# A change to a kernel

A Trainium2 kernel in Tile for eight cores. Each change is traced through the code before it is run; then its result is given, and at the end why.

## The inputs

From the reference program:

~~~python
D_MODEL = 1024
BATCH = 1
SEQ = 256
DEPTH = 2
GRID_W = 64
CTX_LEN = 256
LN_EPS = 1e-5
HEAD_DIM = 64
N_HEADS_A = D_MODEL // (2 * HEAD_DIM)
V_DIM = 2 * HEAD_DIM
QK_W = N_HEADS_A * 2 * HEAD_DIM
V_W = N_HEADS_A * V_DIM
ATTN_OUT = V_W
ATTN_SCALE = HEAD_DIM ** -0.5
Q_BLOCK = 128
ROPE_BASE = 10000.0
ROPE_AXIS_PAIRS = HEAD_DIM // 4
CHUNK = 128
SGU_GROUPS = 4
SGU_W = D_MODEL // 2
SGU_GC = SGU_W // SGU_GROUPS
AB_IN = 2 * QK_W + V_W + 2 * SGU_W
AB_OUT = ATTN_OUT + SGU_W
AB_SPLITS = [QK_W, 2 * QK_W, 2 * QK_W + V_W, 2 * QK_W + V_W + SGU_W]
POOL_WINDOWS = (2, 4, 8, 16)
N_POOL_GROUPS = len(POOL_WINDOWS)
POOL_W = D_MODEL
POOL_GC = POOL_W // N_POOL_GROUPS
P_HEADS = 8
N_KEYS = 128
N_EXPERTS = N_KEYS * N_KEYS
P_TOPK = 16
D_KEY = 256
D_KEY_HALF = D_KEY // 2
PEER_BLOCK = 128
kernel_name = 'hybrid_diffattn_sgu_pool_peer_trunk'
~~~

The reference program's inputs, by name, type and shape, before any split over the cores:

~~~text
x: bfloat16 [1, 256, 1024]
c: bfloat16 [1, 1024]
ctx: bfloat16 [1, 256, 1024]
c_ctx: bfloat16 [1024]
ada_w: bfloat16 [2, 1024, 6144]
ada_b: bfloat16 [2, 6144]
ln_g: bfloat16 [2, 2, 1024]
ln_b: bfloat16 [2, 2, 1024]
ab_w_in: bfloat16 [1, 1024, 4096]
ab_w_out: bfloat16 [1, 1536, 1024]
diff_lam: bfloat16 [1, 4, 64]
diff_norm_g: bfloat16 [1, 128]
sgu_ln_g: bfloat16 [1, 512]
sgu_ln_b: bfloat16 [1, 512]
sgu_w: bfloat16 [1, 4, 128, 128]
sgu_b: bfloat16 [1, 4, 128]
pool_w_in: bfloat16 [1, 1024, 1024]
pool_w_grp: bfloat16 [1, 4, 256, 256]
pool_scale: bfloat16 [1, 1024]
pool_w_out: bfloat16 [1, 1024, 1024]
peer_wq: bfloat16 [2, 1024, 2048]
peer_keys: bfloat16 [2, 8, 2, 128, 128]
peer_u: bfloat16 [2, 16384, 1024]
peer_v: bfloat16 [2, 16384, 1024]
~~~

## The kernel

This version passes the check below. Parts that the changes do not touch are left out, as marked.

~~~python
import contextlib
import math
import numpy as np
import ml_dtypes
import concourse.bass as bass
from concourse import mybir
import concourse.kernels.custom_comms.mesh as mesh
BF = mybir.dt.bfloat16
F32 = mybir.dt.float32
U16 = mybir.dt.uint16
ACT = mybir.ActivationFunctionType
ALU = mybir.AluOpType
AX = mybir.AxisListType
RG = [list(range(8))]
ALPHA = 4.0 ** 0.25
EPS = 1e-5
LAM_INIT = 0.8 - 0.6 * math.exp(0.0)
NEG = -3.0e38
LN_EXP = "natural_log_exp_and_others"
GELU = "gelu_apprx_tanh_and_others"
def input_shard_spec():
    s8 = ("core_a", "core_b", "hbm")
# ... lines 23 to 33 left out
def _consts():
    bf = ml_dtypes.bfloat16
    rows = np.repeat(np.arange(4, dtype=np.float32), 64)
    cols = np.tile(np.arange(64, dtype=np.float32), 4)
# ... lines 38 to 55 left out
    for S in range(8):
# ... lines 57 to 63 left out
    iota = np.tile(np.arange(128, dtype=np.float32), (128, 1))
    def raw(a):
        return np.ascontiguousarray(a).view(np.uint16)
# ... lines 67 to 72 left out
def kernel(tc, ins, outs):
# ... lines 74 to 76 left out
    V, T, S, G = nc.vector, nc.tensor, nc.scalar, nc.gpsimd
    with contextlib.ExitStack() as st:
        P = st.enter_context(tc.sbuf_pool(name="main", bufs=1))
        W2 = st.enter_context(tc.sbuf_pool(name="work", bufs=2))
        PU = st.enter_context(tc.psum_pool(name="psU", bufs=3))
        PV = st.enter_context(tc.psum_pool(name="psV", bufs=3))
        PT = st.enter_context(tc.psum_pool(name="psT", bufs=2))
        st.enter_context(tc.manual_schedule())
        cnt = [0]
        def nm(s):
            cnt[0] += 1
            return "%s_%d" % (s, cnt[0])
        def sb(shape, dt, name, tag=None):
            return P.tile(shape, dt, name=nm(name), tag=tag or name)
        def wk(shape, dt, tag):
            return W2.tile(shape, dt, name=nm(tag), tag=tag)
        def pu(shape, dt=F32):
            return PU.tile(shape, dt, name=nm("pu"), tag="U")
        def pv(shape, dt=F32):
            return PV.tile(shape, dt, name=nm("pv"), tag="V")
        def pt(shape, dt=BF):
            return PT.tile(shape, dt, name=nm("pt"), tag="T")
        def evac(o, i, k):
            if k % 2 == 0:
                V.tensor_copy(o, i)
            else:
                S.copy(o, i)
        hist = []
        SYNC = mybir.DependencyInfo(mybir.DependencyClass.Sync, mybir.DependencyReason.DATA)
        def ld(o, i, after=None, depth=0):
            d = nc.sync.dma_start(o, i).ins
            if after is not None:
                tc.add_manual_dep(d, after.name, SYNC, reason="paced load")
# ... lines 110 to 112 left out
            if depth:
                acc = n
                for (pd, pn) in reversed(hist):
                    acc += pn
                    if acc > (depth << 18):
                        tc.add_manual_dep(d, pd.name, SYNC, reason="paced load")
# ... lines 119 to 121 left out
        def bc(ap, n, ax):
            sh = list(ap.shape)
            sh.insert(ax, n)
            return ap.unsqueeze(ax).to_broadcast(sh)
# ... lines 126 to 148 left out
        def tcols(rows, n, name):
            p = pt([128, n])
            T.transpose(p[:], rows, ident[0:n, 0:n])
            c = sb([128, n], F32, name)
            V.tensor_copy(c[:], p[:])
            return c
        wz = sb([128, 512], BF, "wz")
        V.memset(wz[:], 0.0)
        epst = sb([128, 1], F32, "epst")
        V.memset(epst[:], EPS)
        def warm(n):
            p = pt([128, 512], F32)
            for _ in range(n):
                T.matmul(p[:], wz[:, 0:128], wz[:], start=True, stop=True)
        warm(12)
        th = sb([128, 2, 8], F32, "th")
        S.activation(th[:], craw[:], ACT.Tanh, scale=0.5)
        V.scalar_tensor_tensor(th[:], th[:], 1.0, craw[:], ALU.add, ALU.mult)
        sil = sb([128, 8, 2], BF, "sil")
        V.tensor_scalar(sil[:].rearrange("p k s -> p s k"), th[:], 0.5, None, ALU.mult)
        bA0 = tcols(brA[0:2, :], 2, "bA0")
        def ada(Aw, n, bias, ns, name, ps=None):
            pm = (ps or pv)([128, n, ns], F32)
            e = None
            for m in range(n):
                for k in range(8):
                    mm = T.matmul(pm[:, m, :], Aw[:, k, m * 128:(m + 1) * 128], sil[:, k, 0:ns], start=(k == 0), stop=(k == 7))
                    e = e or mm.ins
            src = sb([128, n, ns], F32, name + "s")
            V.tensor_tensor(src[:], pm[:], bc(bias, ns, 2), ALU.add)
            M = sb([128, 8, n * ns], F32, name)
            mesh.tile_mesh_allgather_device(tc, M[:], src[:].rearrange("p m s -> p (m s)"), "R p m -> S p R m", replica_groups=RG)
            return M[:].rearrange("p r (m s) -> p (r m) s", s=ns), e
        M0a, ev = ada(A0a, 2, bA0[:], 2, "M0a")
        win = R2[:, 3072:6144].rearrange("p (k s n) -> p k s n", k=8, s=3)
        ld(win[:, :, 1, :], wv[:, :, bass.ds(pid * 128 + 1024, 128)], after=ev)
        ld(brA[2:6, :], ins["ada_b"][0, bass.ds(pid * 512 + 2048, 512)].rearrange("(m p) -> m p", p=128), depth=5)
        ld(brA[6:12, :], ins["ada_b"][1, bass.ds(pid * 768, 768)].rearrange("(m p) -> m p", p=128), depth=5)
        cB = sb([128, 128, 16], BF, "cB", "GT")[:].rearrange("p a b -> p (a b)")[:, 0:1280].bitcast(U16)
        ld(win[:, :, 0, :], wv[:, :, bass.ds(pid * 128, 128)], depth=5)
        ld(cB[:, 0:1152], dr["cB"][:, 0:1152], depth=5)
        rot = cB[:, 0:128].bitcast(BF)
        cosT = cB[:, 128:640].bitcast(F32)
        sinT = cB[:, 640:1152].bitcast(F32)
        iota = cB[:, 1152:1280].bitcast(BF)
        sgw = sb([128, 128], BF, "sgw")
        ld(sgw[:], ins["sgu_w"][0, 0], depth=5)
        sgl = sb([128, 2, 64], BF, "sgl")
        ld(sgl[:, 0, :], ins["sgu_ln_g"][0].partition_broadcast(128), depth=5)
        ld(sgl[:, 1, :], ins["sgu_ln_b"][0].partition_broadcast(128), depth=5)
        ld(win[:, :, 2, :], wv[:, :, bass.ds(pid * 128 + 2048, 128)], depth=5)
        ld(cB[:, 1152:1280], dr["cB"][:, 1152:1280], depth=5)
        lamr = sb([128, 4, 64], BF, "lamr")
        ld(lamr[:], ins["diff_lam"][0].partition_broadcast(128), depth=5)
        A0b = R2[:, 6144:10240].rearrange("p (k n) -> p k n", k=8)
        for h in range(4):
            ld(A0b[:, h * 2:h * 2 + 2], adv[0, :, h * 2:h * 2 + 2, bass.ds(pid * 512 + 2048, 512)], depth=5)
            if h == 1:
                brB = sb([74, 128], BF, "brB")
                ld(brB[0:32, :], ins["ln_g"][:].rearrange("l s (k p) -> (l s k) p", p=128), depth=5)
                ld(brB[32:64, :], ins["ln_b"][:].rearrange("l s (k p) -> (l s k) p", p=128), depth=5)
                ld(brB[64:65, :], ins["diff_norm_g"][:], depth=5)
                ld(brB[65:66, :], ins["sgu_b"][0], depth=5)
                ld(brB[66:74, :], ins["pool_scale"][0].rearrange("(m p) -> m p", p=128), depth=5)
        uview = ins["peer_u"][:].rearrange("l (i p) d -> l p i d", p=128)
        vview = ins["peer_v"][:].rearrange("l (i p) d -> l p i d", p=128)
        R3 = sb([128, 16, 1024], BF, "R3")
        wo_ = sb([128, 128, 16], BF, "wo_")[:].rearrange("p a b -> p (a b)")
        woa = wo_[:, 0:1024]
        wob = wo_[:, 1024:2048]
        V.memset(wo_[64:128, 1024:2048], 0.0)
        xo32 = sb([32, 1024], BF, "xo32")[:]
        keys, wq = [None, None], [None, None]
        def load_q(l):
            keys[l] = sb([128, 2, 128], BF, "keys%d" % l)
            ld(keys[l][:], ins["peer_keys"][l, 0].rearrange("h k d -> k h d"), depth=5)
            wq[l] = sb([128, 8, 256], BF, "wq%d" % l, "wq")
            for h in range(2):
                ld(wq[l][:, h * 4:h * 4 + 4], ins["peer_wq"][l].rearrange("(k p) n -> p k n", p=128)[:, h * 4:h * 4 + 4], depth=5)
        ld(woa, ins["ab_w_out"][0, bass.ds(pid * 128, 128), :], depth=5)
        ld(wob[0:64], ins["ab_w_out"][0, bass.ds(pid * 64 + 1024, 64), :], depth=5)
        ld(xo32, ins["x"][0, bass.ds(pid * 32, 32), :], depth=5)
        for i in range(0, 4):
            ld(R3[:, i], uview[0, :, i], depth=5)
        A1 = R4[:, 0:6144].rearrange("p (k n) -> p k n", k=8)
        load_q(0)
        for i in range(4, 10):
            ld(R3[:, i], uview[0, :, i], depth=4)
        Wi = R4[:, 6144:14336].rearrange("p (k n) -> p k n", k=8)
        Wg = R4[:, 14336:16384].rearrange("p (g c n) -> p g c n", g=4, c=2)
        uT = [None, None]
        vS = [None, None]
        vS[0] = sb([128, 16, 1024], BF, "vS0", "R2")
        pmb = sb([48, 128], BF, "pmb")
        def load_v0(ev):
            for i in range(12, 16):
                ld(R3[:, i], uview[0, :, i], after=zi["in"] if i == 12 else None, depth=4)
            for i in range(16):
                ld(vS[0][:, i], vview[0, :, i], after=ev if i == 0 else None, depth=4)
            for h in range(4):
                ld(A1[:, h * 2:h * 2 + 2], adv[1, :, h * 2:h * 2 + 2, bass.ds(pid * 768, 768)], depth=3)
            ld(pmb[:], dr["pool"][bass.ds(pid * 48, 48), :], depth=3)
        def load_pool(b):
            for k in (range(3, 8) if b else range(3)):
                ld(Wi[:, k], ins["pool_w_in"][0, k * 128:k * 128 + 128], after=zi["gt"] if k in (0, 3) else None, depth=4)
            if b:
                for g in range(4):
                    ld(Wg[:, g], ins["pool_w_grp"][0, g].rearrange("(c p) n -> p c n", p=128), depth=4)
        fill = []
        late = []
        def F(n, eng=None, big=None):
            for _ in range(min(n, len(fill))):
                fill.pop(0)(eng, big)
        def queue_u(l, raw):
            uT[l] = sb([128, 16, 8, 128], BF, "uT_%d" % l, "uT")
            def chunk(i, eng, big):
                p = (big or pu)([128, 8, 128], BF)
                for k in range(8):
                    T.transpose(p[:, k, :], raw[:, i, k * 128:(k + 1) * 128], ident)
                if eng == "later":
                    late.append(lambda e: evac(uT[l][:, i, :, :], p[:], e))
                else:
                    evac(uT[l][:, i, :, :], p[:], i if eng is None else eng)
            fill.extend([(lambda eng, big, i=i: chunk(i, eng, big)) for i in range(16)])
        queue_u(0, R3)
        sc1 = sb([128, 8, 2], F32, "sc1")
        hx = R4[:, 10240:12288].rearrange("p (k n) -> p k n", k=8)
        hc = R4[:, 12288:14336].rearrange("p (k n) -> p k n", k=8)
        def xt(si, src, dst):
            ps_ = []
            for h in range(2):
                p = (pv if si else pu)([128, 4, 256], BF)
                for k in range(4):
                    for b in range(2):
                        T.transpose(p[:, k, b * 128:(b + 1) * 128], src[:, b, (h * 4 + k) * 128:(h * 4 + k + 1) * 128], ident)
                ps_.append(p)
            if si == 0:
                V.tensor_scalar(sc1[:], M0a[:, 8:16, :], 1.0, None, ALU.add)
            for h in range(2):
                for k in range(h * 4, h * 4 + 4):
                    if h == 0:
                        V.tensor_scalar(dst[:, k, :], ps_[h][:, k % 4, :], sc1[:, k, si:si + 1], M0a[:, k, si:si + 1], ALU.mult, ALU.add)
                    else:
                        S.activation(dst[:, k, :], ps_[h][:, k % 4, :], ACT.Identity, bias=M0a[:, k, si:si + 1], scale=sc1[:, k, si:si + 1])
        xt(0, xs, hx)
        warm(6)
        xt(1, cs, hc)
        gd_ = wk([128, 8, 256], BF, "Gd")[:].rearrange("p a b -> p (a b)")
        gA = gd_[:, 0:512].bitcast(F32).rearrange("p (b n) -> p b n", b=2)
        sst = sb([128, 2, 2], F32, "sst")
        sqj = sb([128, 128], F32, "sqj")
        pA = pv([128, 2, 128])
        for b in range(2):
            for k in range(8):
                T.matmul(pA[:, b, :], hx[:, k, b * 128:b * 128 + 128], wsg[:, k, :], start=(k == 0), stop=(k == 7))
        for b in range(2):
            S.activation(gA[:, b, 64:128], pA[:, b, 64:128], ACT.Gelu_apprx_tanh, accum_out=sst[:, b, 0:1])
            S.activation(gA[:, b, 0:64], pA[:, b, 0:64], ACT.Gelu_apprx_tanh)
            S.activation(sqj[:, 0:64], gA[:, b, 64:128], ACT.Square, accum_out=sst[:, b, 1:2])
        sall = sb([128, 8, 4], F32, "sall")
        mesh.tile_mesh_allgather_device(tc, sall[:], sst[:].rearrange("p b s -> p (b s)"), "R p m -> S p R m", replica_groups=RG)
        qk = gd_[:, 512:1024].rearrange("p (s n) -> p s n", s=2)
        kT = gd_[:, 1024:1536]
        qT = sb([128, 256], BF, "qT")
        t1 = R4[:, 14336:15360].bitcast(F32).rearrange("p (s n) -> p s n", s=2)
        t2 = R4[:, 15360:16384].bitcast(F32).rearrange("p (s n) -> p s n", s=2)
        def proj(s, src):
            p = pv([128, 256])
            for k in range(8):
                T.matmul(p[:], win[:, k, s, :], src[:, k, :], start=(k == 0), stop=(k == 7))
            return p
        def rope(s, p, o):
            prot = pt([128, 256], F32)
            T.matmul(prot[:], rot, qk[:, s], start=True, stop=True)
            V.tensor_tensor(t1[:, s], p[:], cosT, ALU.mult)
            V.tensor_tensor(t2[:, s], prot[:], sinT, ALU.mult)
            V.tensor_tensor(o, t1[:, s], t2[:, s], ALU.add)
        pk = proj(1, hx)
        V.tensor_copy(qk[:, 1], pk[:])
        pq = proj(0, hx)
        rope(1, pk, kT[:, 256:512])
        V.tensor_copy(qk[:, 0], pq[:])
        pkc = proj(1, hc)
        rope(0, pq, qT[:])
        S.copy(kT[:, 0:256], pkc[:])
        S.preload_act_table_set(LN_EXP)
        lp = sb([128, 2, 64], F32, "lp")
        G.tensor_tensor(lp[:], lamr[:, 0:4:2, :], lamr[:, 1:4:2, :], ALU.mult)
        pidg = nc.gpsimd.partition_id()
        def fold(gi, sc, sh, name):
            A = sb([128, 8], F32, name + "A")
            B = sb([128, 8], F32, name + "B")
            s1 = wk([128, 8], F32, "fs")
            G.tensor_scalar(s1[:], sc, 1.0, None, ALU.add)
            G.tensor_tensor(A[:], lng[:, gi * 8:gi * 8 + 8], s1[:], ALU.mult)
            G.tensor_tensor(B[:], lnb[:, gi * 8:gi * 8 + 8], s1[:], ALU.mult)
            G.tensor_tensor(B[:], B[:], sh, ALU.add)
            return A[:], B[:]
        aoT = sb([128, 2, 8, 16], BF, "aoT")
        asc = sb([128, 8, 512], BF, "asc", "act")
        ssq = sb([128, 2], F32, "ssq")
        rst = sb([128, 2], F32, "rst")
        Z = sb([128, 2, 2], F32, "Z")
        mx = sb([128, 4], F32, "mx")
        rz = sb([128, 2, 2], F32, "rz")
        def score(b, m):
            pS = (pv if b and m else pu)([128, 512])
            T.matmul(pS[:], qT[m * 64:m * 64 + 64, b * 128:b * 128 + 128], kT[m * 64:m * 64 + 64, :], start=True, stop=True)
            c = b * 2 + m
            yield
            V.tensor_reduce(mx[:, c:c + 1], pS[:], AX.X, ALU.max)
            V.tensor_scalar(mx[:, c:c + 1], mx[:, c:c + 1], -0.125, None, ALU.mult)
            S.activation(asc[:, c], pS[:], ACT.Exp, bias=mx[:, c:c + 1], scale=0.125, accum_out=Z[:, b, m:m + 1])
        sm = sb([128, 2, 2], F32, "sm")
        svr = sb([128, 2], F32, "svr")
        srs = sb([128, 2], F32, "srs")
        ls = sb([128, 2], F32, "ls")
        le = sb([128, 2], F32, "le")
        lam = sb([128, 1], F32, "lam")
        po = [None, None]
        o32 = sb([128, 768], F32, "o32", "zz")[:, 0:512].rearrange("p (b s n) -> p b s n", b=2, s=2)
        def tr(b, m, eng):
            c = b * 2 + m
            pT = (pu if b else pt)([128, 4, 128], BF)
            for jj in range(4):
                T.transpose(pT[:, jj, :], asc[:, c, jj * 128:(jj + 1) * 128], ident)
            aT = asc[:, 4 + c].rearrange("p (j n) -> p j n", j=4)
            if eng == 0:
                V.tensor_copy(aT, pT[:])
            else:
                S.copy(aT, pT[:])
        def pv_mm(b, m):
            c = b * 2 + m
            if m == 0:
                po[b] = pv([128, 2, 128])
            aT = asc[:, 4 + c].rearrange("p (j n) -> p j n", j=4)
            for jj in range(4):
                T.matmul(po[b][:, m, :], aT[:, jj, :], vv[:, jj, :], start=(jj == 0), stop=(jj == 3))
        def combine(b):
            V.tensor_scalar(o32[:, b, 1], po[b][:, 1, :], rz[:, b, 1:2], None, ALU.mult)
            V.scalar_tensor_tensor(o32[:, b, 0], po[b][:, 0, :], rz[:, b, 0:1], o32[:, b, 1], ALU.mult, ALU.subtract)
            S.activation(sqj[:], o32[:, b, 0], ACT.Square, accum_out=ssq[:, b:b + 1])
            S.activation(rst[:, b:b + 1], ssq[:, b:b + 1], ACT.Ln, bias=epst[:], scale=1.0 / 128)
            S.activation(rst[:, b:b + 1], rst[:, b:b + 1], ACT.Exp, scale=-0.5)
        ao = sb([128, 2, 128], BF, "ao")
        def att_ao(b):
            V.tensor_scalar(ao[:, b], o32[:, b, 0], rst[:, b:b + 1], None, ALU.mult)
        def att_t(b):
            pT = pt([128, 4, 2, 16])
            T.transpose(pT[:].rearrange("p s b t -> p (s b t)"), ao[:, b], ident)
            V.tensor_scalar(aoT[:].rearrange("p b s t -> p s b t")[:, b * 4:b * 4 + 4], pT[:], ng8[:, 0:1], None, ALU.mult)
        V.tensor_reduce(sm[:].rearrange("p b s -> p (b s)"), sall[:].rearrange("p r m -> p m r"), AX.X, ALU.add)
        V.tensor_scalar(sm[:], sm[:], 1.0 / 512, None, ALU.mult)
        V.tensor_tensor(svr[:], sm[:, :, 0], sm[:, :, 0], ALU.mult)
        V.tensor_tensor(svr[:], sm[:, :, 1], svr[:], ALU.subtract)
        S.activation(srs[:], svr[:], ACT.Ln, bias=epst[:])
        S.activation(srs[:], srs[:], ACT.Exp, scale=-0.5)
        V.tensor_reduce(ls[:], lp[:], AX.X, ALU.add)
        S.activation(le[:], ls[:], ACT.Exp)
        vbs = []
        for b in range(2):
            vl = wk([128, 64], F32, "vl")
            G.tensor_scalar(vl[:], gA[:, b, 64:128], sm[:, b, 0:1], srs[:, b:b + 1], ALU.subtract, ALU.mult)
            G.tensor_tensor(vl[:], vl[:], sgl[:, 0, :], ALU.mult)
            vb = wk([128, 64], BF, "vb")
            G.tensor_tensor(vb[:], vl[:], sgl[:, 1, :], ALU.add)
            vbs.append(vb)
        g = sb([128, 2, 64], BF, "g")
        gT = sb([128, 2, 8, 16], BF, "gT")
        G.memset(gT[64:128], 0.0)
        iotaE = sb([128, 128, 16], BF, "iotaE")
        G.tensor_copy(iotaE[:], bc(iota, 16, 2))
        aI = sb([128, 128], F32, "aI")
        G.tensor_scalar(aI[:], ident, ALPHA, None, ALU.mult)
        ones = sb([128, 128], F32, "ones")
        G.memset(ones[:], 1.0 / 1024)
        oneb = sb([128, 128], BF, "oneb")
        G.memset(oneb[:], 1.0 / 1024)
        sc = [score(b, m) for b in range(2) for m in range(2)]
        vv = gd_[:, 1536:2048].rearrange("p (s n) -> p s n", s=4)
        pvv = pv([128, 4, 128], F32)
        def pvv_mm(js):
            for j in js:
                src = hc if j < 2 else hx
                for k in range(8):
                    T.matmul(pvv[:, j, :], src[:, k, (j % 2) * 128:(j % 2) * 128 + 128], win[:, k, 2, :], start=(k == 0), stop=(k == 7))
        for c in range(3):
            next(sc[c])
        pvv_mm((0, 1, 2, 3))
        next(sc[3])
        for c in range(4):
            if c == 2:
                S.copy(vv, pvv[:])
            next(sc[c], None)
        tr(0, 0, 0)
        tr(0, 1, 0)
        V.scalar_tensor_tensor(lam[:], le[:, 0:1], LAM_INIT, le[:, 1:2], ALU.add, ALU.subtract)
        tr(1, 0, 0)
        bA = tcols(brA[:], 12, "bA")
        p = pt([128, 128])
        T.transpose(p[:], sgw[:], ident)
        sgwT = sb([128, 128], BF, "sgwT")
        V.tensor_copy(sgwT[:], p[:])
        pv_mm(0, 0)
        pv_mm(0, 1)
        for b in range(2):
            V.reciprocal(rz[:, b], Z[:, b])
            V.tensor_tensor(rz[:, b, 1:2], rz[:, b, 1:2], lam[:], ALU.mult)
        tr(1, 1, 1)
        combine(0)
        M0b_, _ = ada(A0b, 4, bA[:, 2:6], 1, "M0b", pt)
        M0b = M0b_[:, :, 0]
        bB = tcols(brB[:], 74, "bB")
        lng, lnb = bB[:, 0:32], bB[:, 32:64]
        ngc, sgb, psc = bB[:, 64:65], bB[:, 65:66], bB[:, 66:74]
        ng8 = sb([128, 1], F32, "ng8")
        V.tensor_scalar(ng8[:], ngc, 1.0 - LAM_INIT, None, ALU.mult)
        pv_mm(1, 0)
        pv_mm(1, 1)
        combine(1)
        psg = pv([128, 2, 64])
        for b in range(2):
            T.matmul(psg[:, b], sgwT[:], vbs[b][:], start=True, stop=True)
        att_ao(0)
        for b in range(2):
            V.scalar_tensor_tensor(g[:, b], psg[:, b], sgb, gA[:, b, 0:64], ALU.add, ALU.mult)
        warm(4)
        att_t(0)
        pg = pv([64, 8, 2, 16], BF)
        for b in range(2):
            T.transpose(pg[:, b * 4:b * 4 + 4].rearrange("p s b t -> p (s b t)"), g[:, b], ident)
        for b in range(2):
            S.copy(gT[0:64, b], pg[:, :, b])
        att_ao(1)
        att_t(1)
        f0 = fold(0, M0b[:, 16:24], M0b[:, 8:16], "f0")
        pf = sb([128, 2, 144, 8], BF, "pf")
        rs = sb([128, 192], BF, "rs")
        cur = {}
        def window(b, lo, n):
            v = pf[:, b]
            return bass.AP(v.tensor, v.offset + lo * 8, [list(v.ap[0]), [128, 8], [1, n * 8]])
        def exchange(i, b, stream, n):
            yr = sb([128, 8, 256], BF, "yr", "H")[:].rearrange("p r f -> p (r f)")
            o = yr[:, 0:n * 64].rearrange("p (r f) -> p r f", r=8)
            mesh.tile_mesh_alltoall_device(tc, o, i, replica_groups=RG, stream=stream)
            cur[b] = o
        def rscatter(o, i, stream):
            mesh.tile_mesh_einops_device(tc, o, i, reduce="R p S f -> S p f", op=ALU.add, replica_groups=RG, stream=stream)
        zi = {}
        def out_half(chunks, gate, b, hook, win):
            pfv = pf[:, b, 8:136].rearrange("p n k -> p k n")
            for hh in range(4):
                py = pv([128, 2, 128])
                for d2 in range(2):
                    for ci, (l, r) in enumerate(chunks):
                        T.matmul(py[:, d2, :], l(hh * 2 + d2), r, start=(ci == 0), stop=(ci == len(chunks) - 1))
                    if (hh, d2) == (2, 1):
                        hook()
                k0 = hh * 2
                if hh % 2 == 0:
                    for kk in range(2):
                        S.activation(pfv[:, k0 + kk], py[:, kk], ACT.Identity, scale=gate[:, k0 + kk:k0 + kk + 1])
                else:
                    V.tensor_tensor(pfv[:, k0:k0 + 2], py[:], bc(gate[:, k0:k0 + 2], 128, 2), ALU.mult)
            lo, n = win[b]
            if b:
                exchange(window(b, lo, n), b, b, n)
            else:
                rscatter(rs[:, 0:n * 8], window(b, lo, n), b)
        zz = sb([128, 2, 48, 8], F32, "zz")
        zc = sb([128, 48, 8], F32, "zc")
        zA = sb([128, 48, 8], F32, "zA")
        xg = sb([128, 48, 8], F32, "xg")
        ho = sb([128, 8, 32], BF, "ho")
        msb = sb([128, 48], F32, "msb")
        s2 = sb([128, 2, 48], F32, "s2")
        rsd = sb([128, 48], F32, "rsd")
        def bcv(ap, n):
            return ap.unsqueeze(1).to_broadcast([128, n, 8])
        def psum8(n, res):
            py = pv([128, n, 8], F32)
            o = py[:].rearrange("p t k -> p (t k)")
            T.matmul(o, aI[:], res.rearrange("p t k -> p (t k)"), start=True, stop=False)
            def rest(part):
                for rr in range(8):
                    e = T.matmul(o, ident, part[:, rr, :], start=False, stop=(rr == 7)).ins
                    if rr == 0:
                        zi["in"] = e
                return py[:]
            return rest
        def zsum(res, y, lo, hi):
            z = zz[:, 0, lo:hi]
            V.scalar_tensor_tensor(z, res, ALPHA, y, ALU.mult, ALU.add)
            return z
        def flush(*eng):
            for e in eng:
                if late:
                    late.pop(0)(e)
        def norm(z, lo, hi, A, B, o, mid=None):
            n = hi - lo
            zi["z"] = V.tensor_reduce(s2[:, 0, lo:hi], z, AX.X, ALU.add).ins
            sq = zz[:, 1, lo:hi].bitcast(BF)[:, :, 0:8]
            S.activation(sq, z, ACT.Square)
            p0 = pt([128, n], F32)
            T.matmul(p0[:], ones[:], s2[:, 0, lo:hi], start=True, stop=True)
            p1 = pt([128, n], F32)
            for k in range(8):
                T.matmul(p1[:], oneb[:], sq[:, :, k], start=(k == 0), stop=(k == 7))
            if mid:
                mid()
            m2 = wk([128, 48], F32, "m2")[:, 0:n]
            S.activation(m2, p0[:], ACT.Square)
            ms = msb[:, lo:hi]
            V.tensor_copy(ms, p0[:])
            V.tensor_tensor(m2, p1[:], m2, ALU.subtract)
            V.tensor_tensor(zc[:, lo:hi], z, bc(ms, 8, 2), ALU.subtract)
            S.activation(rsd[:, lo:hi], m2, ACT.Ln, bias=epst[:])
            S.activation(rsd[:, lo:hi], rsd[:, lo:hi], ACT.Exp, scale=-0.5)
            V.tensor_tensor(zA[:, lo:hi], zc[:, lo:hi], bcv(A, n), ALU.mult)
            V.tensor_tensor(zA[:, lo:hi], zA[:, lo:hi], bc(rsd[:, lo:hi], 8, 2), ALU.mult)
            return V.tensor_tensor(o, zA[:, lo:hi], bcv(B, n), ALU.add).ins
        def gather(name):
            H = sb([128, 8, 8, 32], BF, name, "H")
            mesh.tile_mesh_allgather_device(tc, H[:].rearrange("p r k t -> p r (k t)"), ho[:].rearrange("p k t -> p (k t)"), "R p f -> S p R f", replica_groups=RG, stream=2)
            return [H[:, :, :, 0:16], H[:, :, :, 16:32]]
        def residual(g, b, x, cut):
            def wide(v):
                return v.unsqueeze(1).unsqueeze(1).to_broadcast([128, 2, 16, 8])
            w = flat32(xg)
            G.tensor_tensor(w, cut(zc), wide(g), ALU.mult)
            G.tensor_tensor(w, w, cut(rsd).unsqueeze(3).to_broadcast([128, 2, 16, 8]), ALU.mult)
            G.tensor_tensor(x, w, wide(b), ALU.add)
        def flat32(x):
            return x[:, 0:32].rearrange("p (c t) k -> p c t k" if len(x.shape) == 3 else "p (c t) -> p c t", c=2)
        def own48(x):
            return x[:].rearrange("p (c t) k -> p c t k" if len(x.shape) == 3 else "p (c t) -> p c t", c=3)[:, 0:3:2]
        keysT = [None, None]
        def prep_keys(l):
            p = pt([128, 2, 128])
            for h in range(2):
                T.transpose(p[:, h, :], keys[l][:, h, :], ident)
            keysT[l] = sb([128, 2, 128], BF, "keysT%d" % l)
            V.tensor_copy(keysT[l][:], p[:])
        def out_full(gate):
            pfs = pf[:].rearrange("p b n k -> p (b n k)")[:, 0:2048].rearrange("p (s b t k) -> p s b t k", s=8, b=2, k=8)
            pfv = pfs.rearrange("p s b t k -> p k b s t")
            ys = [pv([128, 2, 256]), pv([128, 2, 256]), pv([128, 2, 256]), pu([128, 2, 256])]
            gTv = gT[:].rearrange("p b s t -> p (b s t)")
            aov = aoT[:].rearrange("p b s t -> p (b s t)")
            for d in range(8):
                T.matmul(ys[d // 2][:, d % 2], wob[:, d * 128:d * 128 + 128], gTv, start=(d % 2 == 0), stop=False)
            for d in range(8):
                T.matmul(ys[d // 2][:, d % 2], woa[:, d * 128:d * 128 + 128], aov, start=False, stop=(d % 2 == 1))
            for d2 in range(4):
                pyv = ys[d2][:].rearrange("p k (b s t) -> p k b s t", b=2, s=8)
                for dd in range(2):
                    k = d2 * 2 + dd
                    if d2 % 2 == 0:
                        S.activation(pfv[:, k], pyv[:, dd], ACT.Identity, scale=gate[:, k:k + 1])
                    else:
                        zi["pf"] = V.tensor_scalar(pfv[:, k], pyv[:, dd], gate[:, k:k + 1], None, ALU.mult).ins
            exchange(pfs.rearrange("p s b t k -> p s (b t k)"), None, 0, 32)
        out_full(M0b[:, 0:8])
        for i in range(10, 12):
            ld(R3[:, i], uview[0, :, i], after=zi["pf"] if i == 10 else None, depth=4)
        xr = sb([128, 32, 8], F32, "xr")
        p = pt([128, 8, 32])
# ... lines 617 to 624 left out
        RECT = ((0, 2, 16, 0), (2, 8, 5, 32), (8, 16, 1, 62))
        def scores(l, H):
            pq = pv([128, 2, 128])
            for h in range(2):
                for k in range(8):
                    T.matmul(pq[:, h, :].rearrange("p (r t) -> p r t", r=8), wq[l][:, k, h * 128:h * 128 + 128], H[:, :, k, :], start=(k == 0), stop=(k == 7))
            q = wk([128, 2, 128], BF, "q")
            S.copy(q[:], pq[:])
            F(1, 1)
            s = pv([128, 2, 128])
            for h in range(2):
                T.matmul(s[:, h, :], q[:, h, :], keysT[l][:, h, :], start=True, stop=True)
            return s
        def topk_a(s):
# ... lines 639 to 647 left out
            X = wk([128, 70], F32, "X")
# ... lines 649 to 654 left out
            V.tensor_scalar(nb0[:], cand[:, 0:1], -1.0, None, ALU.mult)
            S.activation(X[:].bitcast(BF).rearrange("p (n w) -> p n w", w=2)[:, :, 0], cand[:], ACT.Exp, bias=nb0[:])
            return s, tv, tmp, cand, X
        def topk_b(part):
# ... lines 659 to 677 left out
            Y = wk([128, 70], F32, "Y")
# ... lines 679 to 689 left out
            Zg = wk([128, 1], F32, "Zg")
            V.tensor_reduce(Zg[:], ye, AX.X, ALU.add)
            PK = wk([128, 3, 16], BF, "PK")
            V.tensor_scalar(PK[:, 0, :], ab[:, 0, :], -1.0, None, ALU.add)
# ... lines 694 to 697 left out
        def send_picks(PK, b):
            pk = pt([48, 128])
            T.transpose(pk[:], PK[:].rearrange("p x k -> p (x k)"), ident)
            ss = wk([48, 128], BF, "ss")
            S.copy(ss[:], pk[:])
            sd = wk([128, 3, 16], BF, "sd")
            mesh.tile_mesh_alltoall_device(tc, sd[:], ss[:], "R (x k) (S t) -> S (R k) x t", sizes={"k": 16}, replica_groups=RG, stream=b)
            return sd
        def onehots(sd, b, st):
            if b == 0:
                st["oh"] = sb([128, 16, 1024], BF, "oh", "R3")
            ohv = st["oh"][:].rearrange("p (a c) d -> p a (c d)", c=2)
            Bo = ohv[:, 2 * b].rearrange("p (j t) -> p j t", t=16)
            Ao = ohv[:, 2 * b + 1].rearrange("p (j t) -> p j t", t=16)
            sh = [128, 128, 16]
            V.tensor_tensor(Bo, iotaE[:], sd[:, 1, :].unsqueeze(1).to_broadcast(sh), ALU.is_equal)
            V.tensor_tensor(Ao, iotaE[:], sd[:, 0, :].unsqueeze(1).to_broadcast(sh), ALU.is_equal)
            V.tensor_tensor(Ao, Ao, sd[:, 2, :].unsqueeze(1).to_broadcast(sh), ALU.mult)
            return Ao, Bo
        def gates(Ao, Bo, b, steps):
            GT = sb([128, 128, 16], BF, "GT%d" % b, "wo_" if b else "GT")
            for t4 in range(4):
                next(steps, None)
                pG = pv([128, 4, 128])
                for tt in range(4):
                    T.matmul(pG[:, tt, :], Bo[:, :, t4 * 4 + tt], Ao[:, :, t4 * 4 + tt], start=True, stop=True)
                zi["gt"] = S.copy(GT[:, :, t4 * 4:t4 * 4 + 4].rearrange("p i t -> p t i"), pG[:]).ins
            Gd = wk([128, 8, 256], BF, "Gd")
            mesh.tile_mesh_alltoall_device(tc, Gd[:], GT[:].rearrange("p (S i) t -> p S (i t)", S=8), replica_groups=RG, stream=b)
            return Gd
        def weigh(act, Gd, b):
            for i4 in range(4):
                a = act[:, b, i4 * 4:i4 * 4 + 4, :].rearrange("p i (r t) -> p i r t", r=8)
                g = Gd[:].rearrange("p r (i t) -> p i r t", i=16)[:, i4 * 4:i4 * 4 + 4]
                w = V.tensor_tensor(a, a, g, ALU.mult).ins
            return w
        def peer(l, H, res, gate, mid, pre_v, norm0, win):
            act = sb([128, 2, 16, 128], BF, "actp", "act")
            st = {}
            pend = []
            def usteps(c):
                b, i4 = divmod(c, 4)
                p = pu([128, 4, 128])
                for ii in range(4):
                    while 16 - len(fill) < min(16, i4 * 4 + ii + 4):
                        F(1, 1)
                    for k in range(8):
                        T.matmul(p[:, ii, :].rearrange("p (r t) -> p r t", r=8), uT[l][:, i4 * 4 + ii, k, :], H[b][:, :, k, :], start=(k == 0), stop=(k == 7))
                    yield
                pend.append((p, b, i4))
            def umm(c):
                for _ in usteps(c):
                    pass
            def ugelu(n):
                for _ in range(n):
                    p, b, i4 = pend.pop(0)
                    S.activation(act[:, b, i4 * 4:i4 * 4 + 4, :], p[:], ACT.Gelu_apprx_tanh)
# ... lines 755 to 796 left out
            pre_v()
            out_half([((lambda d, i=i: vS[l][:, i, d * 128:d * 128 + 128]), act[:, 0, i, :]) for i in range(16)], gate, 0, lambda: None, win)
            def hook():
                n = win[0][1]
                norm0(res[:, 0:n], rs[:, 0:n * 8].rearrange("p (t k) -> p t k", k=8), n)
            if l:
                return act, hook
            out_half([((lambda d, i=i: vS[l][:, i, d * 128:d * 128 + 128]), act[:, 1, i, :]) for i in range(16)], gate, 1, hook, win)
        def mix_norm(z, f, nf, first, second):
            first()
            ev = norm(z, 0, 32, f[0], f[1], ho[:].rearrange("p k t -> p t k"), second)
            H = gather("H")
            flush(1, 0, 1, 0, 0)
            nf(ev)
            return H
        st2 = {}
        HE = sb([128, 10, 128], BF, "HE")
        he = sb([128, 128], BF, "he")
        def fill0(ev):
            residual(lng[:, 0:8], lnb[:, 0:8], own48(res48), flat32)
            G.tensor_copy(he[:].rearrange("p (c t k) -> p c t k", c=2, k=8), res48[:].rearrange("p (c t) k -> p c t k", c=6)[:, 0:6:5])
            G.memset(HE[:, 0], 0.0)
            G.memset(HE[:, 9], 0.0)
            G.memset(pf[:, 0, 136:144], 0.0)
            G.memset(pf[:, 1, 0:8], 0.0)
            mesh.tile_mesh_allgather_device(tc, HE[:, 1:9], he[:], "R p f -> S p R f", replica_groups=RG, stream=2)
            G.tensor_copy(res48[:, 16:24].rearrange("p t k -> p (t k)"), HE[:, bass.ds(pidg + 2, 1), 0:64].rearrange("p o f -> p (o f)"))
            G.tensor_copy(res48[:, 24:32].rearrange("p t k -> p (t k)"), HE[:, bass.ds(pidg, 1), 64:128].rearrange("p o f -> p (o f)"))
            load_v0(ev)
            F(4)
        H = mix_norm(more(cur[None]), f0, fill0, lambda: F(1, "later"), lambda: (F(2, "later"), F(2, "later", pv)))
        def mod1():
            M1_, _ = ada(A1, 6, bA[:, 6:12], 1, "M1", pt)
            M1 = st2["M1"] = M1_[:, :, 0]
            st2["f1"] = fold(1, M1[:, 8:16], M1[:, 0:8], "f1")
            st2["f2"] = fold(2, M1[:, 32:40], M1[:, 24:32], "f2")
        def load_u1(w0):
            u1 = sb([128, 16, 1024], BF, "u1", "R3")
            queue_u(1, u1)
            for i in range(12):
                ld(u1[:, i], uview[1, :, i], after=w0 if i == 0 else None, depth=3)
            Wo = st2["Wo"] = sb([128, 16, 1024], BF, "Wo", "R2")
            for k in range(8):
                ld(Wo[:, k], ins["pool_w_out"][0, k * 128:k * 128 + 128], depth=4)
            for i in range(12, 16):
                ld(u1[:, i], uview[1, :, i], depth=4)
            load_q(1)
            ld(Wo[:, 8, 0:128], dr["bd"][:], depth=4)
        def load_v1(lo, hi, after):
            if lo == 0:
                vS[1] = sb([128, 16, 1024], BF, "vS1", "R4")
            for i in range(lo, hi):
                ld(vS[1][:, i], vview[1, :, i], after=after if i == lo else None, depth=4)
        hp = sb([128, 8, 48], BF, "hp")
        def centre(z, b):
            lo, hi = b * 24, b * 24 + 24
            V.tensor_reduce(s2[:, 0, lo:hi], z, AX.X, ALU.add)
            S.activation(zz[:, 1, lo:hi], z, ACT.Square)
            if b:
# ... lines 856 to 860 left out
            V.tensor_copy(msb[:, lo:hi], pm[:])
            V.tensor_tensor(zc[:, lo:hi], z, bc(msb[:, lo:hi], 8, 2), ALU.subtract)
            V.tensor_tensor(hp[:, :, lo:hi].rearrange("p k t -> p t k"), zc[:, lo:hi], bcv(st2["f1"][0], 24), ALU.mult)
            V.tensor_reduce(s2[:, 1, lo:hi], zz[:, 1, lo:hi], AX.X, ALU.add)
        def rstd_v(pm, n, np):
            m2 = wk([128, 48], F32, "m2")[0:np, 0:n]
            V.tensor_copy(msb[0:np, 0:n], pm[:, 0])
            V.tensor_tensor(m2, msb[0:np, 0:n], msb[0:np, 0:n], ALU.mult)
            V.tensor_tensor(m2, pm[:, 1], m2, ALU.subtract)
            return m2
        def rstd_s(o, m2, np):
            S.activation(o, m2, ACT.Ln, bias=epst[0:np])
            S.activation(o, o, ACT.Exp, scale=-0.5)
        hp = sb([128, 8, 48], BF, "hp")
        def win_mm(b, cj, p):
            for c in cj:
                for k in range(8):
                    T.matmul(p[c // 4][:, c % 4, b * 24:b * 24 + 24], Wi[:, k, c * 128:c * 128 + 128], hp[:, k, b * 24:b * 24 + 24], start=(k == 0), stop=(k == 7))
# ... lines 879 to 884 left out
        BD = tail[:, 128:384].bitcast(F32)
        LG = tail[:, 384:640].bitcast(F32)
        LB = tail[:, 640:896].bitcast(F32)
        rep2 = tail[:, 896:1152].rearrange("p (s t k) -> p s t k", s=2, t=16)
        GB = tail[:, 1152:3200].bitcast(F32)
# ... lines 890 to 897 left out
        G.tensor_copy(ghl[:, 0], g2)
        G.tensor_tensor(glo, g2, ghl[:, 0], ALU.subtract)
        G.tensor_copy(ghl[:, 1], glo)
        def gate_rows(h):
            p = pu([128, 4, 128], F32)
            for k in range(4):
                for w in range(2):
                    T.matmul(p[:, k], ghl[:, w, h * 4 + k:h * 4 + k + 1].to_broadcast([128, 128]), ident, start=(w == 0), stop=(w == 1))
            late.append(lambda e: evac(GB[:, h * 512:h * 512 + 512], p[:].rearrange("p k f -> p (k f)"), e))
        ms = sb([128, 2, 16, 128], BF, "ms", "act")[:].rearrange("p b i t -> p (b i t)")
        zT = ms[:, 0:384].rearrange("p (c n) -> p c n", c=8)
        pz = [pv([128, 4, 48]), pv([128, 4, 48])]
        win_mm(0, range(8), pz)
        for h in range(2):
# ... lines 912 to 921 left out
        T.matmul(pm[:], ones[:], s2[:], start=True, stop=True)
        S.copy(zT[:, 0:4, 24:48], pz[0][:, :, 24:48])
        win_mm(1, range(4, 8), pz)
        flush(1)
# ... lines 926 to 930 left out
        zs = sb([48, 1024], BF, "zs", "xo32")[:].rearrange("p (g n) -> p g n", g=4)
        pg = [pv([48, 2, 256]), pv([48, 2, 256])]
        for g in range(4):
            for c in range(2):
                ev = T.matmul(pg[g // 2][:, g % 2], zT[:, 2 * g + c, :], Wg[:, g, c, :], start=(c == 0), stop=(c == 1)).ins
        F(1, "later")
        for g in range(2):
            V.tensor_scalar(zs[:, g], pg[0][:, g], rc[:, 0:1], None, ALU.mult)
            S.activation(zs[:, 2 + g], pg[1][:, g], ACT.Identity, scale=rc[:, 0:1])
        flush(1, 1)
        x2a = sb([128, 8, 32], F32, "x2a")
# ... lines 942 to 944 left out
        residual(gb[:, 0], gb[:, 1], x2a[:].rearrange("p k (c t) -> p c t k", c=2), own48)
        pmo = [pv([128, 4, 32]), pv([128, 4, 32])]
        m2 = ms[:, 384:640].rearrange("p (c n) -> p c n", c=8)
        for g in range(4):
# ... lines 949 to 952 left out
        def km(x):
            return x.rearrange("p n k -> p (n k)")[:, 0:256].rearrange("p (k n) -> p k n", k=8)
        zk, zck = km(zz[:, 0]), km(zc[:])
        qk2 = zz[:, 1].rearrange("p n k -> p (n k)").bitcast(BF)[:, 0:256].rearrange("p (k n) -> p k n", k=8)
        for j in range(4):
            py = pv([128, 2, 32])
            for dd in range(2):
                d = j * 2 + dd
# ... lines 961 to 968 left out
        pst = [pt([128, 32], F32), pt([128, 32], F32)]
        V.tensor_reduce(s2[:, 0, 0:32], zk.rearrange("p k n -> p n k"), AX.X, ALU.add)
        for d in range(8):
            T.matmul(pst[1][:], oneb[:], qk2[:, d], start=(d == 0), stop=(d == 7))
# ... lines 973 to 975 left out
        F(1, "later")
        F(2, "later", pv)
        mv0, mv1 = msb[:, 0:32], wk([128, 48], F32, "m2")[:, 0:32]
        V.tensor_copy(mv0, pst[0][:])
        S.activation(mv1, pst[0][:], ACT.Square)
        V.tensor_tensor(mv1, pst[1][:], mv1, ALU.subtract)
        S.activation(rsd[:, 0:32], mv1, ACT.Ln, bias=epst[:])
        S.activation(rsd[:, 0:32], rsd[:, 0:32], ACT.Exp, scale=-0.5)
        V.tensor_tensor(zck, zk, bc(mv0, 8, 1), ALU.subtract)
        zAk = km(zA[:])
        V.tensor_tensor(zAk, zck, bc(f2[0], 32, 2), ALU.mult)
        V.tensor_tensor(zAk, zAk, bc(rsd[:, 0:32], 8, 1), ALU.mult)
        ev = V.tensor_tensor(ho[:], zAk, bc(f2[1], 32, 2), ALU.add).ins
        H = gather("H")
# ... lines 990 to 1001 left out
        def nothing(*a):
            pass
        of = sb([128, 8, 2, 16], BF, "of")
        def rows():
            p = pt([128, 2, 128], F32)
            for s in range(2):
                T.matmul(p[:, s], rep2[:, s].rearrange("p t k -> p (t k)"), ident, start=True, stop=True)
            S.copy(LG, p[:, 0])
            S.copy(LB, p[:, 1])
        of = sb([128, 8, 16], BF, "of")
        act, hook = peer(1, H, x3, M1[:, 40:48], nothing, rows,
                         lambda x, y, n: norm(zsum(x, y, 0, n), 0, n, lng[:, 24:32], lnb[:, 24:32], of[:].rearrange("p k t -> p t k")), [(8, 16), (8, 16)])
        for q in range(4):
            p = pv([128, 256])
            for i in range(16):
                T.matmul(p[:], act[:, 1, i, :], vS[1][:, i, q * 256:q * 256 + 256], start=(i == 0), stop=(i == 15))
# ... lines 1018 to 1021 left out
        mesh.tile_mesh_alltoall_device(tc, yr, pft, "R (S t) (k f) -> S (t k) R f", sizes={"t": 16, "k": 8}, replica_groups=RG, stream=1)
        pz = pv([128, 128])
        T.matmul(pz[:], x3[:, 16:32].rearrange("p t k -> p (t k)"), aI[:], start=True, stop=False)
        oview = out[0].rearrange("(R b p) f -> b p R f", b=2, p=16)
        OA = sb([16, 2, 8, 1024], BF, "OA", "R3")
        oc = sb([48, 1024], BF, "oc", "xo32")[0:16, :].rearrange("p (k f) -> p k f", k=8)
        for hh in range(2):
            p = pt([16, 4, 128])
            for k4 in range(4):
                T.transpose(p[:, k4, :], of[:, hh * 4 + k4], ident)
            S.copy(oc[:, hh * 4:hh * 4 + 4, :], p[:])
        mesh.tile_mesh_allgather_device(tc, OA[:, 0], oc.rearrange("p k f -> p (k f)"), "R p f -> S p R f", replica_groups=RG, stream=2)
        nc.sync.dma_start(out=oview[0], in_=OA[:, 0])
# ... lines 1035 to 1037 left out
        S.activation(sq, pz[:], ACT.Square, accum_out=st1[:, 1:2])
        V.tensor_reduce(st1[:, 0:1], pz[:], AX.X, ALU.add)
        pm = pt([128, 2], F32)
        T.matmul(pm[:], BD, st1[:], start=True, stop=True)
# ... lines 1042 to 1045 left out
        V.scalar_tensor_tensor(rl[:], pm[:, 0:1], mn[:, 0:1], mn[:, 1:2], ALU.mult, ALU.add)
        S.activation(rl[:], rl[:], ACT.Ln, bias=epst[:])
        S.activation(rl[:], rl[:], ACT.Exp, scale=-0.5)
        V.scalar_tensor_tensor(zL, pz[:], mn[:, 0:1], LG, ALU.add, ALU.mult)
        V.scalar_tensor_tensor(ob, zL, rl[:, 0:1], LB, ALU.mult, ALU.add)
# ... lines 1051 to 1053 left out
~~~

## The check

Each version is built for the chip and then run in the instruction-level simulator with its race detector on. The run must end, and the outputs must be finite and agree with the reference within bounds. A version can fail by a data race, a semaphore race, a deadlock, NaN or inf, wrong values, a read of memory that it has not written, or a refusal by the build. The simulator fills memory that was never written with NaN and refuses most reads of bytes that still belong to an earlier tile. Tile gives a tile its slot at its first write; tiles of one tag take their slots in the order in which the code first writes them, while other ready work may be reordered; a deadlock over slots is found when the kernel is built.

## Change 1, to the kernel above

~~~diff
--- before.py
+++ after.py
@@ -327,7 +327,7 @@
         V.tensor_copy(qk[:, 1], pk[:])
         pq = proj(0, hx)
         rope(1, pk, kT[:, 256:512])
-        V.tensor_copy(qk[:, 0], pq[:])
+        S.copy(qk[:, 0], pq[:])
         pkc = proj(1, hc)
         rope(0, pq, qT[:])
         S.copy(kT[:, 0:256], pkc[:])
@@ -397,14 +397,33 @@
             pT = pt([128, 4, 2, 16])
             T.transpose(pT[:].rearrange("p s b t -> p (s b t)"), ao[:, b], ident)
             V.tensor_scalar(aoT[:].rearrange("p b s t -> p s b t")[:, b * 4:b * 4 + 4], pT[:], ng8[:, 0:1], None, ALU.mult)
-        V.tensor_reduce(sm[:].rearrange("p b s -> p (b s)"), sall[:].rearrange("p r m -> p m r"), AX.X, ALU.add)
-        V.tensor_scalar(sm[:], sm[:], 1.0 / 512, None, ALU.mult)
-        V.tensor_tensor(svr[:], sm[:, :, 0], sm[:, :, 0], ALU.mult)
-        V.tensor_tensor(svr[:], sm[:, :, 1], svr[:], ALU.subtract)
-        S.activation(srs[:], svr[:], ACT.Ln, bias=epst[:])
-        S.activation(srs[:], srs[:], ACT.Exp, scale=-0.5)
-        V.tensor_reduce(ls[:], lp[:], AX.X, ALU.add)
-        S.activation(le[:], ls[:], ACT.Exp)
+        for n in (4, 2, 1):
+            G.tensor_tensor(sall[:, 0:n], sall[:, 0:n], sall[:, n:2 * n], ALU.add)
+        G.tensor_scalar(sm[:].rearrange("p b s -> p (b s)"), sall[:, 0], 1.0 / 512, None, ALU.mult)
+        G.tensor_tensor(svr[:], sm[:, :, 0], sm[:, :, 0], ALU.mult)
+        G.tensor_tensor(svr[:], sm[:, :, 1], svr[:], ALU.subtract)
+        sc = [score(b, m) for b in range(2) for m in range(2)]
+        vv = gd_[:, 1536:2048].rearrange("p (s n) -> p s n", s=4)
+        pvv = pv([128, 4, 128], F32)
+        def pvv_mm(js):
+            for j in js:
+                src = hc if j < 2 else hx
+                for k in range(8):
+                    T.matmul(pvv[:, j, :], src[:, k, (j % 2) * 128:(j % 2) * 128 + 128], win[:, k, 2, :], start=(k == 0), stop=(k == 7))
+        for c in range(3):
+            next(sc[c])
+        pvv_mm((0, 1, 2))
+        next(sc[3])
+        pvv_mm((3,))
+        for c in range(4):
+            next(sc[c], None)
+            if c == 0:
+                S.activation(srs[:], svr[:], ACT.Ln, bias=epst[:])
+                S.activation(srs[:], srs[:], ACT.Exp, scale=-0.5)
+                V.tensor_reduce(ls[:], lp[:], AX.X, ALU.add)
+                S.activation(le[:], ls[:], ACT.Exp)
+            if c == 2:
+                S.copy(vv, pvv[:])
         vbs = []
         for b in range(2):
             vl = wk([128, 64], F32, "vl")
@@ -424,22 +443,6 @@
         G.memset(ones[:], 1.0 / 1024)
         oneb = sb([128, 128], BF, "oneb")
         G.memset(oneb[:], 1.0 / 1024)
-        sc = [score(b, m) for b in range(2) for m in range(2)]
-        vv = gd_[:, 1536:2048].rearrange("p (s n) -> p s n", s=4)
-        pvv = pv([128, 4, 128], F32)
-        def pvv_mm(js):
-            for j in js:
-                src = hc if j < 2 else hx
-                for k in range(8):
-                    T.matmul(pvv[:, j, :], src[:, k, (j % 2) * 128:(j % 2) * 128 + 128], win[:, k, 2, :], start=(k == 0), stop=(k == 7))
-        for c in range(3):
-            next(sc[c])
-        pvv_mm((0, 1, 2, 3))
-        next(sc[3])
-        for c in range(4):
-            if c == 2:
-                S.copy(vv, pvv[:])
-            next(sc[c], None)
         tr(0, 0, 0)
         tr(0, 1, 0)
         V.scalar_tensor_tensor(lam[:], le[:, 0:1], LAM_INIT, le[:, 1:2], ALU.add, ALU.subtract)
~~~

### Trace

1. The diff, hunk by hunk.
 - Hunk 1: `V.tensor_copy(qk[:, 1]...)` stays; `qk[:, 0]` is now written by `S.copy(qk[:, 0], pq[:])`. It touches the bf16 slice of `gd_` (columns 512 to 768) and one "V" PSUM bank.
 - Hunk 2: the `V.tensor_reduce` over `sall` becomes three GpSimd adds in place, then GpSimd scale, square and subtract into `sm` and `svr`. The block `sc`, `vv`, `pvv`, `pvv_mm` moves up, ahead of the `vbs` loop. The matmuls of `pvv` split as (0,1,2) and (3,). The Ln/Exp for `srs`, the reduce to `ls` and the Exp for `le` move into the c loop after c == 0. `S.copy(vv, pvv[:])` now follows `next(sc[2], None)`.
 - Hunk 3: the old block is removed from after `oneb`.

2. Engine legality of hunk 1. ScalarE may read PSUM and write SBUF. `pq` is [128, 256] fp32, 1 KiB in one bank; `qk[:, 0]` is [128, 256] bf16. The only readers of `qk[:, 0]` are `T.matmul(prot[:], rot, qk[:, s]...)` in `rope(0, ...)`, printed after the copy, so Tile orders the read behind the write. `pq` is also read in `rope(0)` by `V.tensor_tensor(t1[:, s], p[:], cosT, ALU.mult)`. Could ScalarE and VectorE be in that bank together? Both are tracked accesses to one tile, and Tile's bank tracker serializes two engines in one bank. The pair is ordered.

3. Scalar order in hunk 1. The queue holds the gelu and Square activations, the `qk[:, 0]` copy, `S.copy(kT[:, 0:256], pkc[:])`, then `S.preload_act_table_set(LN_EXP)`. The copy needs `pq` only, which needs `hx` and `win`. `pkc` comes from the tensor queue after the rope(1) rotation, which waits on VectorE's `qk[:, 1]`. Nothing the scalar copy waits for sits behind it. Copy is a filler function in every set.

4. "V" slots up to here, three banks. Order of tiles from `pA` on: `pA`, `pk`, `pq`, `pkc`, then `pvv` and `score(1,1)`'s tile. `pkc` takes `pA`'s slot once the gelus have read it. The old order of first writes after `pkc` was: `pvv` (by `pvv_mm`), then `pS` of c=3 at `next(sc[3])`. In the new text `pvv` is first written by `pvv_mm((0, 1, 2))`, then c=3's `pS`, then `pvv_mm((3,))` writes an already placed tile. The same order: `pvv` takes `pk`'s slot, freed by the t1 read in rope(1); `pS` takes `pq`'s slot, freed by the t1 read in rope(0). Each release precedes the request in its own queue's text.

5. Does splitting `pvv` break accumulation? `pvv` is [128, 4, 128] fp32, 2048 bytes, one bank. Group j writes columns 128j to 128j+127 with start at k=0 and stop at k=7, and each group ends before the next starts. The start of j=3 clears bits across the bank but no data, and groups 0 to 2 are already complete. The `next(sc[3])` matmul between them goes to another bank. So values hold.

6. Scores and "U". `score(b, m)` uses `pv if b and m else pu`, so c=0,1,2 take three "U" banks. Before them `xt(0)` used two U tiles, one read by VectorE and the other by ScalarE in `xt`. No `F(...)` calls sit in the move. The next U user is `tr(1, 0, 0)`, printed after all four score readers. So U is served in the order 0, 1, 2, then tr; score 0 can take the third bank, unused until then, and the others come after a printed release.

7. The operands of the moved block. `qT` is written by `rope(0, pq, qT[:])`; `kT` by `rope(1)` and `S.copy`; `win[:, k, 2]` by the load; `hc` and `hx` by `xt`. All are before the new position. `asc`, `Z`, `mx` are declared above `score`. `t1` and `t2` occupy `R4` columns 14336 to 16384, disjoint from `hx` and `hc` at 10240 to 14336. `vv` is columns 1536 to 2048 of `gd_`, disjoint from `gA` (0 to 512), `qk` (512 to 1024) and `kT` (1024 to 1536).

8. The generator and the loop by hand. The first `next(sc[c])` for c=0..2 runs to `yield`; so does `next(sc[3])`. Loop c=0: reduce, scale, Exp to `asc[:, 0]`, then Ln, Exp, `ls`, `le`. c=1: the second score. c=2: the third, then `S.copy(vv, pvv[:])`. c=3: the fourth, and the generator ends with default None. `asc[:, 0]` to `asc[:, 3]` and all `Z` entries are written. `vv` is first read in `pv_mm(0, 0)`, after it.

9. The in-place fold on GpSimd. `sall` is [128, 8, 4] fp32. n=4: rows 0 to 3 get rows 0 to 3 plus 4 to 7. n=2: rows 0,1 get rows 0,1 plus 2,3. n=1: row 0 gets row 0 plus row 1. Row 0 then holds all eight ranks' sums, 4 values as (b s). Output and first input are the same bytes element for element; the second input is disjoint. `G.tensor_scalar(sm..., sall[:, 0], 1.0 / 512, ...)` maps [128, 4] to [128, 4]. Old layout: `sall` "p r m -> p m r" reduced over r, giving m = (b s). It agrees. Nothing later in print reads `sall`; `aI`, `ones` and others have their own tags.

10. Does GpSimd to GpSimd need a wait? Consecutive Pool instructions are no barrier between Q7 cores, as the Trainium skill's GPSIMD page warns; the hazard that page names is reading partitions a different core wrote. These operands all stay on their own 128 partitions at one start, so each core reads its own. Tile also orders the tracked writes. All operands are SBUF, so no PSUM rule is met. The first add waits for the gather into `sall`, tracked by `sall[:]`.

11. Can the GpSimd queue stall in a cycle? In front of the fold are `lp` and the partition id; the gather is issued earlier in text. `lp` needs `lamr`, loaded. Behind it, `vl` needs `sm` (GpSimd) and `srs` (ScalarE). `srs` sits in ScalarE's queue after score c=0's Exp, which depends on VectorE and TensorE. Does any of those wait for GpSimd work behind `vl`? `ident` and `iota` users aside, `score`, `pvv_mm`, `tr` and `pv_mm` need none of `iotaE`, `aI`, `ones`, `oneb`. ScalarE waits at Ln for `svr`, GpSimd waits only on the gather and `lamr`. No loop forms.

12. `svr` to `srs`. `svr` = mean of squares minus mean squared: `G.tensor_tensor(svr, sm[:, :, 0], sm[:, :, 0], mult)`, then subtract in place, `sm[:, :, 1]` minus `svr`. Same as before. Ln takes `bias=epst[:]`, so a slightly negative rounding is covered as before; the pairwise sum differs only in fp32 rounding. `srs` is still written, in the text, before `vl` reads `srs[:, b:b + 1]`, since the `vbs` loop follows the c loop. `le` precedes its reader `lam`, printed after.

13. Names. `sm`, `svr`, `srs`, `ls`, `le` are declared above the moved text. `sc` is bound as before; `fold`'s parameter is its own, and `sc1` is a separate name. Loop variables `c` and `n` at kernel scope: `nm`, `warm` and the others that use `n` have it as a parameter. `score` assigns its own local `c`, so the outer `c` does not reach it. `pvv_mm` reads `pvv`, `hc`, `hx`, `win`; `win` is not rebound before the calls.

14. VectorE order: `ls` reduce waits on `lp` from GpSimd, whose own wait is a load. It sits between score 0 and score 1 work. `lp` is ahead of the fold in GpSimd's queue, so VectorE does not wait for the gather. ScalarE does wait for it at Ln, and with it scores 1 to 3; their PSUM tiles stay held, and TensorE then waits in `tr(0, 1, 0)`. The gather needs only `sst`, whose writers were issued before, on every core, so this delay ends.

15. Weighing. No step reached a failure. The riskiest new access is ScalarE's Ln on `svr` ahead of scores 1 to 3, closed by the GpSimd queue needing only `sall` and `lamr` before it writes `svr`; next is the in-place fold of `sall`, closed within each add by disjoint rows n to 2n and between the adds by Tile ordering the tracked writes. The forecast is a pass, with the remaining doubt on slot order under the manual schedule.

Verdict before the run: it passes the check (chance of passing: 88 in 100).

### Result

The version passed the check.

## Why change 1 passed

A near version read memory that it had not written, or went out of bounds:

~~~text
concourse.bass_interp.WorkerFailure: Worker process crashed during simulation: 1 (exit code 1), 2 (exit code 1), 3 (exit code 1), 4 (exit code 1), 5 (exit code 1), 6 (exit code 1), 7 (exit code 1), 8 (exit code 1)
Worker 1 raised RuntimeError: Attempt to read data for sbuf tensor srs_56_380 (id: 47) accessed memory that's uninitialized
(The other workers' errors are in this exception's `raised`, and on stderr.)
~~~

From that version to this one:

~~~diff
--- before.py
+++ after.py
@@ -403,23 +403,4 @@
         G.tensor_tensor(svr[:], sm[:, :, 0], sm[:, :, 0], ALU.mult)
         G.tensor_tensor(svr[:], sm[:, :, 1], svr[:], ALU.subtract)
-        vbs = []
-        for b in range(2):
-            vl = wk([128, 64], F32, "vl")
-            G.tensor_scalar(vl[:], gA[:, b, 64:128], sm[:, b, 0:1], srs[:, b:b + 1], ALU.subtract, ALU.mult)
-            G.tensor_tensor(vl[:], vl[:], sgl[:, 0, :], ALU.mult)
-            vb = wk([128, 64], BF, "vb")
-            G.tensor_tensor(vb[:], vl[:], sgl[:, 1, :], ALU.add)
-            vbs.append(vb)
-        g = sb([128, 2, 64], BF, "g")
-        gT = sb([128, 2, 8, 16], BF, "gT")
-        G.memset(gT[64:128], 0.0)
-        iotaE = sb([128, 128, 16], BF, "iotaE")
-        G.tensor_copy(iotaE[:], bc(iota, 16, 2))
-        aI = sb([128, 128], F32, "aI")
-        G.tensor_scalar(aI[:], ident, ALPHA, None, ALU.mult)
-        ones = sb([128, 128], F32, "ones")
-        G.memset(ones[:], 1.0 / 1024)
-        oneb = sb([128, 128], BF, "oneb")
-        G.memset(oneb[:], 1.0 / 1024)
         sc = [score(b, m) for b in range(2) for m in range(2)]
         vv = gd_[:, 1536:2048].rearrange("p (s n) -> p s n", s=4)
@@ -444,4 +425,23 @@
             if c == 2:
                 S.copy(vv, pvv[:])
+        vbs = []
+        for b in range(2):
+            vl = wk([128, 64], F32, "vl")
+            G.tensor_scalar(vl[:], gA[:, b, 64:128], sm[:, b, 0:1], srs[:, b:b + 1], ALU.subtract, ALU.mult)
+            G.tensor_tensor(vl[:], vl[:], sgl[:, 0, :], ALU.mult)
+            vb = wk([128, 64], BF, "vb")
+            G.tensor_tensor(vb[:], vl[:], sgl[:, 1, :], ALU.add)
+            vbs.append(vb)
+        g = sb([128, 2, 64], BF, "g")
+        gT = sb([128, 2, 8, 16], BF, "gT")
+        G.memset(gT[64:128], 0.0)
+        iotaE = sb([128, 128, 16], BF, "iotaE")
+        G.tensor_copy(iotaE[:], bc(iota, 16, 2))
+        aI = sb([128, 128], F32, "aI")
+        G.tensor_scalar(aI[:], ident, ALPHA, None, ALU.mult)
+        ones = sb([128, 128], F32, "ones")
+        G.memset(ones[:], 1.0 / 1024)
+        oneb = sb([128, 128], BF, "oneb")
+        G.memset(oneb[:], 1.0 / 1024)
         tr(0, 0, 0)
         tr(0, 1, 0)
~~~

The pass turns on the text order of the writes of `srs` and the `vbs` loop that reads it. The change carries the writes of `srs` into the score loop, under `if c == 0:`, as `S.activation(srs[:], svr[:], ACT.Ln, bias=epst[:])` and the in-place Exp. Its reader is `G.tensor_scalar(vl[:], gA[:, b, 64:128], sm[:, b, 0:1], srs[:, b:b + 1], ...)`. In this version the `vbs` loop stands after the score loop, so both writes are traced first and Tile makes GpSimd wait for them.

The near version has the same arithmetic, but its `vbs` loop stands before `sc = [score(b, m) ...]` and so before those writes. Dependencies are recorded as instructions are traced. A read printed ahead of the only writes gets no wait on them; the later write is held behind the read instead. `vl` then takes `srs` from memory nobody has written, and the message names that tensor: `srs_56_380`, "uninitialized". Both hunks, removal above and insertion below, are that one move.

The ordering rule comes from how Tile tracks accesses, the refusal from the message. The original kernel was protected because the Ln and Exp stood above `vbs`, with only the `ls` reduce and the `le` Exp between. Neither version was run on a chip.

The trace in hindsight. The forecast was right. Step 12 decided it: `srs` is written "before `vl` reads `srs[:, b:b + 1]`, since the `vbs` loop follows the c loop". The near run confirms that this order carries the case; step 15 nevertheless ranked the Ln wait and the in-place fold higher.

Step 13 is false where it says "`nm`, `warm` and the others that use `n` have it as a parameter". `nm` takes `s` and uses no `n`; `norm` assigns `n` in its body; `ld` uses `acc = n` without such a parameter, and the lines that would bind it are left out.

Step 11's claim of no cycle partly rests on the gather's own instructions, which are not printed. The pass settles that doubt and step 15's slot order for the simulator.

To carry over. When a statement's writes are moved into a later loop under Tile, list every reader of what they write and check that each stands after the new position in the text, since a reader traced first gets no wait on them.
